# A change to a kernel

A Trainium2 kernel in Tile for eight cores. Each change is traced through the code before it is run; then its result is given, and at the end why.

## The inputs

From the reference program:

~~~python
D_MODEL = 1024
BATCH = 1
SEQ = 256
DEPTH = 2
PLE_DIM = 256
D_FF = 2752
M_HEADS = 4
M_HEAD_DIM = 256
M_WIDTH = M_HEADS * M_HEAD_DIM
M_CHUNK = 64
CONV_K = 4
A_Q_HEADS = 16
A_KV_HEADS = 4
A_HEAD_DIM = 64
A_GROUP = A_Q_HEADS // A_KV_HEADS
A_WIDTH = A_Q_HEADS * A_HEAD_DIM
A_KV_WIDTH = A_KV_HEADS * A_HEAD_DIM
WINDOW = 128
A_BLOCK = 128
EPS = 1e-6
N_IN = 4 * M_WIDTH + 2 * M_HEADS + A_WIDTH + 2 * A_KV_WIDTH + 2 * D_MODEL
kernel_name = "hybrid_mlstm_swa_macaron_ple"
_drawn_inputs = setup_float32
def setup_float32(seed: int = 0) -> dict:
    key = jax.random.key(0)
    ks = jax.random.split(key, 32)
    def w(k, fan_in, fan_out, scale=1.0):
        return jax.random.normal(k, (DEPTH, fan_in, fan_out), jnp.float32) * (scale * fan_in ** -0.5)
    def gain(k, n):
        return 1.0 + 0.05 * jax.random.normal(k, (DEPTH, n), jnp.float32)
    f_bias = jnp.linspace(3.0, 6.0, M_HEADS, dtype=jnp.float32)[None, :] + 0.1 * jax.random.normal(ks[10], (DEPTH, M_HEADS), jnp.float32)
    return {
        "x": jax.random.normal(ks[0], (BATCH, SEQ, D_MODEL), jnp.float32),
        "p": jax.random.normal(ks[1], (DEPTH, BATCH, SEQ, PLE_DIM), jnp.float32),
        "ffn1_norm": gain(ks[2], D_MODEL),
        "ffn1_w_gate": w(ks[3], D_MODEL, D_FF),
        "ffn1_w_up": w(ks[4], D_MODEL, D_FF),
        "ffn1_w_down": w(ks[5], D_FF, D_MODEL, 0.5),
        "mix_norm": gain(ks[6], D_MODEL),
        "w_in": w(ks[7], D_MODEL, N_IN),
        "m_conv_w": jax.random.normal(ks[8], (DEPTH, CONV_K, 2 * M_WIDTH), jnp.float32) * (CONV_K ** -0.5),
        "m_conv_b": 0.02 * jax.random.normal(ks[9], (DEPTH, 2 * M_WIDTH), jnp.float32),
        "m_igate_b": 0.1 * jax.random.normal(ks[11], (DEPTH, M_HEADS), jnp.float32),
        "m_fgate_b": f_bias,
        "m_out_norm": gain(ks[12], M_WIDTH),
        "a_q_norm": gain(ks[13], A_HEAD_DIM),
        "a_k_norm": gain(ks[14], A_HEAD_DIM),
        "a_sinks": 0.5 * jax.random.normal(ks[15], (DEPTH, A_Q_HEADS), jnp.float32),
        "w_branch_m": w(ks[16], M_WIDTH, D_MODEL),
        "w_branch_a": w(ks[17], A_WIDTH, D_MODEL),
        "w_out": w(ks[18], D_MODEL, D_MODEL, 0.5),
        "ffn2_norm": gain(ks[19], D_MODEL),
        "ffn2_w_gate": w(ks[20], D_MODEL, D_FF),
        "ffn2_w_up": w(ks[21], D_MODEL, D_FF),
        "ffn2_w_down": w(ks[22], D_FF, D_MODEL, 0.5),
        "ple_norm": gain(ks[23], D_MODEL),
        "ple_gate_w": w(ks[24], D_MODEL, D_MODEL),
        "ple_proj_w": w(ks[25], PLE_DIM, D_MODEL, 0.5),
    }
def setup_float32(seed=0):
    import zlib
    import numpy as np
    out = dict(_drawn_inputs(seed))
    spreads = {}
    factors = {'ffn1_norm': 3.786,
     'mix_norm': 3.174,
     'm_conv_b': 46.192,
     'm_igate_b': 200.0,
     'm_out_norm': 5.676,
     'a_q_norm': 8.0,
     'a_k_norm': 8.0,
     'a_sinks': 56.852,
     'ffn2_norm': 4.157,
     'ple_norm': 37.663}
    for name, (base, spread) in spreads.items():
        noise = np.random.default_rng([zlib.crc32(name.encode()), seed]).standard_normal(out[name].shape)
        drawn = base * np.exp(spread * noise) if base else spread * noise
        out[name] = __import__('jax').numpy.asarray(drawn.astype(out[name].dtype))
    for name, factor in factors.items():
        out[name] = (out[name] * factor).astype(out[name].dtype)
    return out
def setup_inputs():
    return {k: jnp.asarray(v).astype(jnp.bfloat16) for k, v in setup_float32(0).items()}
~~~

## The kernel

This version passes the check below. Parts that the changes do not touch are left out, as marked.

~~~python
import math
import concourse.bass as bass
from concourse import mybir
BF = mybir.dt.bfloat16
HF = mybir.dt.float16
F32 = mybir.dt.float32
AF = mybir.ActivationFunctionType
ALU = mybir.AluOpType
AX = mybir.AxisListType
GROUP = [list(range(8))]
ALL = ("core_a", "core_b", "hbm")
PAIR = ("core_a", "core_b")
P = 128
T = 256
KC = 8
EPS = 1e-6
HALF = (slice(0, 128), slice(128, 256))
def input_shard_spec():
    return {
        "ffn1_w_gate": (None, None, ALL),
        "ffn1_w_up": (None, None, ALL),
        "ffn1_w_down": (None, ALL, None),
# ... lines 23 to 38 left out
def kernel(tc, ins, outs):
    nc = tc.nc
    pid = nc.sync.partition_id()
    head = nc.sync.snap(pid // 2)
    with (
        tc.sbuf_pool(name="const", bufs=1) as cp,
        tc.sbuf_pool(name="wts", bufs=1) as wp,
        tc.sbuf_pool(name="exch", bufs=1) as xp,
        tc.sbuf_pool(name="work", bufs=2) as kp,
        tc.psum_pool(name="ps", bufs=1) as pp,
    ):
        Kernel(tc, nc, ins, outs, pid, head, cp, wp, xp, kp, pp).run()
class Kernel:
    def __init__(self, tc, nc, ins, outs, pid, head, cp, wp, xp, kp, pp):
        self.tc, self.nc, self.ins, self.outs = tc, nc, ins, outs
        self.pid, self.head = pid, head
        self.cp, self.wp, self.xp, self.kp, self.pp = cp, wp, xp, kp, pp
    def const(self, name, shape, dt):
        return self.cp.tile(shape, dt, name=name, tag=name)
    def work(self, name, shape, dt, bufs=2):
        if name in ("it", "ft", "ab", "lf", "nm"):
            return self.kp.tile(shape, dt, name=name, tag="rowf", bufs=3)
        if name in ("am", "d2", "hm", "ma", "mm", "tp", "pls", "gz"):
            return self.kp.tile(shape, dt, name=name, tag="f32", bufs=4)
        if name in ("hb", "ho"):
            return self.kp.tile(shape, dt, name=name, tag={"hb": "hg", "ho": "sq"}[name], bufs=2)
        if name in ("aqk", "ar", "tg", "asq", "qn", "act", "hmb", "ha", "mg", "e2"):
            bufs = 1
        return self.kp.tile(shape, dt, name=name, tag=name, bufs=bufs)
    def psA(self, name, dt=F32, shape=None):
        return self.pp.tile(shape or [P, 512], dt, name=name, tag="A", bufs=4)
    def psB(self, name, dt=F32, shape=None):
        return self.pp.tile(shape or [P, 512], dt, name=name, tag="B", bufs=3)
    def psS(self, name, dt=F32, shape=None):
        return self.pp.tile(shape or [P, 512], dt, name=name, tag="S", bufs=1)
# ... lines 74 to 103 left out
    def table(self, name):
        self.nc.scalar.preload_act_table_set({"silu": "silu_and_others", "ln": "natural_log_exp_and_others"}[name])
    def mm(self, *a, **k):
        self.last = self.nc.tensor.matmul(*a, **k)
        return self.last
    def warm(self, n):
        if n <= 0:
            return
        pw = self.psS("wm")
        for _ in range(n):
            self.nc.tensor.matmul(pw[:], self.wz[:, 0:P], self.wz[:], start=True, stop=True)
    def emit(self, gate):
        key, cost, fn = self.queue.pop(0)
        d = fn()
        if gate is not None:
            self.tc.add_manual_dep(d.ins, gate.ins.name, mybir.DependencyInfo(mybir.DependencyClass.Sync, mybir.DependencyReason.DATA), reason="weight load pacing")
        return cost
    def pump(self, us, gate=None):
        self.credit = min(self.credit + us, 6.0)
        while self.queue and self.credit > 0.5 * self.queue[0][1]:
            self.credit -= self.emit(gate or self.last)
    def need(self, nm, L):
        while any(q[0] == (nm, L) for q in self.queue):
            self.emit(self.last)
        return self.W[{"mix": "mix", "pps": "ple", "f1d": "f1", "f2d": "f2"}.get(nm[:3], nm), L]
    def plan(self):
        nc, ins = self.nc, self.ins
        pid, head = self.pid, self.head
        self.W, self.queue, self.credit = {}, [], 0.0
        W = self.W
        def lazy(key, name, shape, bufs=2):
            def get():
                d = W.setdefault(key, {})
                if name not in d:
                    d[name] = self.wtile(name, shape, bufs)
                return d[name]
            return get
        def add(key, cost, out, src):
            self.queue.append((key, cost, lambda: nc.sync.dma_start(out=out(), in_=src())))
        def ffn(L, nm, key):
            step = 4 if (key, L) == ("f1", 0) else 2
            key = (key, L)
            wg, wu, wd = lazy(key, "wg", [P, KC, 344]), lazy(key, "wu", [P, KC, 344]), lazy(key, "wd", [P, 3, 1024])
            for t, n in ((wg, "_w_gate"), (wu, "_w_up")):
                for k in range(0, KC, step):
                    add(key, 0.26 * step, lambda t=t, k=k: t()[:, k : k + step, :], lambda n=n, k=k: ins[nm + n][L].rearrange("(k p) f -> p k f", p=P)[:, k : k + step, :])
            d = ins[nm + "_w_down"]
# ... lines 151 to 156 left out
        def mix(L):
            key = ("mix", L)
            win = ins["w_in"]
            def sub(n):
                return ("mix" + n, L)
            def sl(s, t, c0, off, n, cost, ks=(0, 8)):
                add(sub(s), cost, lambda: t()[:, ks[0] : ks[1], c0 : c0 + n], lambda: win[L, :, bass.ds(off, n)].rearrange("(k p) f -> p k f", p=P)[:, ks[0] : ks[1], :])
            qk = lazy(key, "wqk", [P, KC, 256])
            for o in range(2):
                sl("qk", qk, o * P, pid * P + o * 1024, P, 1.4)
            aqk = lazy(key, "waqk", [P, KC, 256])
            sl("aqk", aqk, 0, pid * P + 4104, P, 1.4)
            t = lazy(key, "wifr", [P, KC, 8])
            add(sub("if"), 0.45, lambda: t()[:], lambda: win[L, :, 4096:4104].rearrange("(k p) f -> p k f", p=P))
            g = lazy(key, "wgt", [P, KC, 384])
            sl("aqj", aqk, 128, head * 64 + 5128, 64, 0.8)
            v = lazy(key, "wv", [P, KC, 320])
            for k in (0, 4):
                sl("v", v, 0, pid * P + 2048, P, 0.73, (k, k + 4))
# ... lines 176 to 178 left out
            for k in (0, 4):
                sl("o", g, 0, pid * P + 3072, P, 0.73, (k, k + 4))
            b = lazy(key, "wb", [P, 3, KC, P])
            half = ((0, 4), (4, 8))
            def br(o, n):
                for k, e in half:
                    add(sub("b"), 0.73, lambda k=k, e=e: b()[:, o, k:e], lambda k=k, e=e: ins[n][L].rearrange("(k p) f -> p k f", p=P)[:, k:e, :])
# ... lines 186 to 192 left out
        def ple(L):
            key = ("ple", L)
            wg, wp, pn = lazy(key, "wpg", [P, KC, P]), lazy(key, "wpp", [P, 2, P]), lazy(key, "pn", [P, 2, T])
            kp = ("pps", L)
            add(kp, 0.4, lambda: pn()[:], lambda: ins["p"][L, 0].rearrange("(a p) f -> p a f", p=P))
            add(kp, 0.4, lambda: wp()[:], lambda: ins["ple_proj_w"][L].rearrange("(k p) f -> p k f", p=P))
            def rest():
                for k in (0, 4):
                    add(key, 0.73, lambda k=k: wg()[:, k : k + 4], lambda k=k: ins["ple_gate_w"][L].rearrange("(k p) f -> p k f", p=P)[:, k : k + 4])
            return rest
        for L in range(2):
# ... lines 204 to 208 left out
    def share(self, L, name, shape, dt, init=None, bufs=1):
        key = (L, name)
        if key not in self.shared:
            t = self.work(name, shape, dt, bufs=bufs)
            if init is not None:
                init(t)
            self.shared[key] = t
        return self.shared[key]
# ... lines 217 to 259 left out
    def masks(self):
        nc = self.nc
        self.maskT = self.const("maskT", [P, P], BF)
        nc.gpsimd.memset(self.maskT[:], 0.0)
        nc.gpsimd.affine_select(self.maskT[:], self.maskT[:], pattern=[[1, P]], compare_op=ALU.is_ge, fill=-1e30, base=0, channel_multiplier=-1)
        self.maskA = self.const("maskA", [P, 2, P], BF)
        nc.gpsimd.memset(self.maskA[:], 0.0)
        nc.gpsimd.affine_select(self.maskA[:, 0, :], self.maskA[:, 0, :], pattern=[[1, P]], compare_op=ALU.is_gt, fill=-1e30, base=0, channel_multiplier=-1)
        nc.gpsimd.affine_select(self.maskA[:, 1, :], self.maskA[:, 1, :], pattern=[[-1, P]], compare_op=ALU.is_ge, fill=-1e30, base=0, channel_multiplier=1)
    def exchange_tiles(self):
        xp = self.xp
        n = 3
        self.hT = [xp.tile([P, KC, T], HF, name=f"hT{i}", tag=f"hT{i}") for i in range(n)]
        self.st = [xp.tile([8, T], BF, name=f"st{i}", tag=f"st{i}") for i in range(n)]
        self.a2a = [xp.tile([P, KC, T], HF, name=f"a2a{i}", tag=f"a2a{i}") for i in range(2)]
        self.hmG = xp.tile([P, KC, T], HF, name="hmG", tag="hmG")
        self.haG = xp.tile([P, KC, T], HF, name="haG", tag="haG")
        self.mgG = xp.tile([P, KC, T], HF, name="mgG", tag="mgG")
        self.qkG = xp.tile([P, 8, 2, T], HF, name="qkG", tag="qkG")
        self.outG = xp.tile([P, 2, KC, P], BF, name="outG", tag="outG")
        return [t[:] for t in [*self.hT, *self.st, *self.a2a, self.hmG, self.haG, self.mgG, self.qkG, self.outG]]
    def sem(self):
        s = self.cc.sems[self.sem_i]
        self.sem_i += 1
        return s
    def gather(self, dst, src, pat="R p f -> S p R f", **kw):
        s = self.sem()
        kw = kw or {"repeat": pat}
        inc = self.cc.remote_dma_broadcast_einops(dst, src, remote_sem=s, **kw)
        self.cc.wait_inc(s, inc, acquire=[dst])
    def load_x(self):
        nc = self.nc
        x = self.ins["x"]
        self.xa = self.kp.tile([P, 2, 1024], BF, name="xa", tag="dn", bufs=1)
        for a in range(2):
            nc.sync.dma_start(out=self.xa[:, a, :], in_=x[0, a * P : (a + 1) * P, :])
        self.xo = self.const("xo", [P, 2, P], BF)
        self.prow = self.const("prow", [10, P], BF)
        self.frow = self.const("frow", [8, P], BF)
        ins = self.ins
        nc.scalar.dma_start(out=self.frow[:], in_=ins["ffn1_norm"][0].rearrange("(k p) -> k p", p=P))
        self.crow = self.const("crow", [10, 2 * P], BF)
    def pool_params(self):
        nc, ins = self.nc, self.ins
        for i, n in enumerate(("mix_norm", "ffn2_norm", "ple_norm", "m_out_norm")):
            nc.gpsimd.dma_start(out=self.prow[2 + 2 * i : 4 + 2 * i, :], in_=ins[n][:, :])
        self.arow = self.const("arow", [4, P], BF)
        for i, n in enumerate(("a_q_norm", "a_k_norm")):
            nc.gpsimd.dma_start(out=self.arow[2 * i : 2 * i + 2, 0:64], in_=ins[n][:, :])
        self.sinkb = self.const("sink_b", [P, 4], BF)
        nc.gpsimd.dma_start(out=self.sinkb[:], in_=ins["a_sinks"][:, :].flatten()[None, :].to_broadcast([P, 4]))
        self.gbb = self.const("gb_b", [1, 4], BF)
        nc.gpsimd.dma_start(out=self.gbb[:, 0:2], in_=ins["m_igate_b"][:, :].rearrange("l o -> o l"))
        nc.gpsimd.dma_start(out=self.gbb[:, 2:4], in_=ins["m_fgate_b"][:, :].rearrange("l o -> o l"))
    def early_params(self):
        nc, ins = self.nc, self.ins
        nc.sync.dma_start(out=self.prow[0:2, :], in_=ins["ffn1_norm"][:, bass.ds(self.pid * P, P)])
        nc.sync.dma_start(out=self.xo[:], in_=ins["x"][0, :, bass.ds(self.pid * P, P)].rearrange("(a p) f -> p a f", p=P))
    def late_params(self):
        nc, ins = self.nc, self.ins
        for o in range(2):
            nc.sync.dma_start(out=self.crow[0:8, o * P : (o + 1) * P], in_=ins["m_conv_w"][:, :, bass.ds(self.pid * P + o * 1024, P)].rearrange("l j c -> (l j) c"))
            nc.sync.dma_start(out=self.crow[8:10, o * P : (o + 1) * P], in_=ins["m_conv_b"][:, bass.ds(self.pid * P + o * 1024, P)])
    def first_input(self):
        nc = self.nc
        xT = self.xT = self.hT[2]
        self.warm(7)
        self.gf = self.const("gf", [P, 8], F32)
        pw = self.psS("pgf", BF, [P, 8])
        nc.tensor.transpose(pw[:], self.frow[:], self.ident[0:8, 0:8])
        nc.vector.tensor_copy(self.gf[:], pw[:])
        self.xms = self.const("xms", [P, 2], F32)
        self.table("silu")
        junk = self.kp.tile([P, 1024], BF, name="junk", tag="sc", bufs=2)
        for a in range(2):
            nc.scalar.activation(junk[:], self.xa[:, a, :], AF.Square, scale=1.0 / 32, accum_out=self.xms[:, a : a + 1])
        for half in range(2):
            pt = self.psA("xtp", BF, [P, 4, T])
            for a in range(2):
                for k in range(4):
                    kk = half * 4 + k
                    nc.tensor.transpose(pt[:, k, a * P : (a + 1) * P], self.xa[:, a, kk * P : (kk + 1) * P], self.ident[:])
            for k in range(4):
                kk = half * 4 + k
                if kk in (4, 6):
                    nc.scalar.activation(xT[:, kk, :], pt[:, k, :], AF.Copy, scale=self.gf[:, kk : kk + 1])
                else:
                    nc.vector.tensor_scalar(xT[:, kk, :], pt[:, k, :], self.gf[:, kk : kk + 1], None, ALU.mult)
    def params_a(self):
        nc = self.nc
        pw = self.psB("pgp", BF, [P, 16])
        nc.tensor.transpose(pw[:, 0:10], self.prow[:], self.ident[0:10, 0:10])
        pt = self.psB("pt", BF, [P, T])
        for a in range(2):
            nc.tensor.transpose(pt[:, a * P : (a + 1) * P], self.xo[:, a, :], self.ident[:])
        self.gp = self.const("gp", [P, 10], F32)
        nc.vector.tensor_copy(self.gp[:], pw[:, 0:10])
        nc.vector.tensor_copy(self.h[:], pt[:])
        self.gph = self.const("gph", [P, 8], F32)
        nc.vector.tensor_scalar(self.gph[:], self.gp[:, 0:8], 0.5, None, ALU.mult)
    def params_b(self):
        nc = self.nc
        pc = self.psA("pcw", BF, [P, 2, 16])
        for i in range(2):
            nc.tensor.transpose(pc[:, i, 0:10], self.crow[:, i * P : (i + 1) * P], self.ident[0:10, 0:10])
        self.cwp = self.const("cwp", [P, 2, 10], F32)
        nc.vector.tensor_copy(self.cwp[:], pc[:, :, 0:10])
    def params_c(self):
        nc = self.nc
        pw = self.psS("pga", BF, [P, 16])
        nc.tensor.transpose(pw[:, 10:14], self.arow[:], self.ident[0:4, 0:4])
        self.ga = self.const("ga", [P, 4], F32)
        nc.vector.tensor_copy(self.ga[:], pw[:, 10:14])
        self.gaa = self.const("gaa", [64, 2], F32)
        nc.vector.tensor_tensor(self.gaa[:], self.ga[0:64, 0:2], self.ga[0:64, 2:4], ALU.mult)
    def pool_consts(self):
        nc = self.nc
        self.ghead = nc.gpsimd.snap(nc.gpsimd.partition_id() // 2)
        nc.gpsimd.tensor_copy(self.arow[:, 64:128], self.arow[:, 0:64])
        self.sink = self.const("sink", [P, 4], F32)
        nc.gpsimd.tensor_copy(self.sink[:], self.sinkb[:])
        self.nsink = self.const("nsink", [P, 4], F32)
        nc.gpsimd.tensor_scalar(self.nsink[:], self.sink[:], -1.0, None, ALU.mult)
        self.gb = self.const("gb", [1, 4], F32)
        nc.gpsimd.tensor_copy(self.gb[:], self.gbb[:])
    def conv_diag(self, L):
        nc = self.nc
        dg = self.wp.tile([P, 2, 4, P], BF, name="dg", tag="dg", bufs=1)
        for i in range(2):
            for j in range(4):
                nc.vector.tensor_scalar(dg[:, i, j, :], self.ident[:], self.cwp[:, i, 4 * L + j : 4 * L + j + 1], None, ALU.mult)
        return dg
    def wtile(self, name, shape, bufs):
        return self.wp.tile(shape, BF, name=name, tag=name, bufs=bufs)
    def pre_h(self, gi):
        if gi is None:
            return None
        hgp = self.work("hgp", [P, T], F32, bufs=1)
        self.nc.vector.tensor_scalar(hgp[:], self.h[:], self.gp[:, gi : gi + 1], None, ALU.mult)
        return hgp
    def send_h(self, x, src, hgp, gi):
        nc = self.nc
        ts = HALF[x]
        i = self.hi % 3
        hg = self.work("hg", [P, P], HF)
        self.hg = nc.vector.scalar_tensor_tensor(hg[:], src, self.gph[:, gi : gi + 1], hgp[:, ts], ALU.mult, ALU.add)
        self.gather(self.hT[i][:, :, ts], hg[:])
        nc.vector.scalar_tensor_tensor(self.h[:, ts], src, 0.5, self.h[:, ts], ALU.mult, ALU.add)
        sq = self.work("sq", [P, P], BF)
        self.sqi = nc.scalar.activation(sq[:], self.h[:, ts], AF.Square)
        self.hi += x
        return sq, i
    def send_st(self, x, sq):
        nc = self.nc
        ts = HALF[x]
        sq, i = sq
        ps = self.psS("pst", F32, [1, P])
        nc.tensor.matmul(ps[:], self.ones[:, 0:1], sq[:], start=True, stop=True)
        row = self.work("row", [1, P], BF)
        nc.scalar.activation(row[:], ps[:], AF.Copy)
        self.gather(self.st[i][:, ts], row[:], pat="R p f -> S (R p) f")
    def defer(self, x, sq):
        self.pend.append((x, sq))
    def flush(self):
        for x, sq in self.pend:
            self.send_st(x, sq)
        self.pend = []
    def recv(self):
        i = (self.hi - 1) % 3
        return self.hT[i], self.st[i]
    def rstd_col(self, x, st, k=1.0):
        nc = self.nc
        rcol = self.work("rcol", [P, 1], F32, bufs=4)
        vc = self.work("vc", [P, 1], F32)
        if st is None:
            nc.vector.tensor_scalar(vc[:], self.xms[:, x : x + 1], EPS, None, ALU.add)
        else:
            ps = self.psA("pcol", F32, [P, 1])
            self.mm(ps[:], st[:, HALF[x]], self.inv_d[:], start=True, stop=True)
            nc.vector.tensor_scalar(vc[:], ps[:], k, k * EPS, ALU.mult, ALU.add)
        nc.gpsimd.tensor_tensor(rcol[:], vc[:], self.nhalf[:, 0:1], ALU.pow)
        return rcol
    def rstd_from(self, ps, k):
        nc = self.nc
        rcol = self.work("rcol", [P, 1], F32, bufs=4)
        vc = self.work("vc", [P, 1], F32)
        nc.vector.tensor_scalar(vc[:], ps[:], k, k * EPS, ALU.mult, ALU.add)
        nc.gpsimd.tensor_tensor(rcol[:], vc[:], self.nhalf[:, 0:1], ALU.pow)
        return rcol
    def ffn(self, L, nm, gnext):
# ... lines 450 to 458 left out
        act = self.work("act", [P, 3, T], HF)
        def proj(wt, x, tag, pump, mid=None):
            ps = (self.psB if wt is wg else self.psA)(tag, F32, [P, 344])
            for k in range(KC):
                self.mm(ps[:], hT[:, k, HALF[x]], wt[:, k, :], start=(k == 0), stop=(k == 7))
                if k == 3:
                    if mid is not None:
                        mid()
                    if x == 0:
                        self.flush()
                    if (nm, L) != ("f1", 0):
                        self.pump(pump)
            return ps
        def glu(pg, pu, rcol):
            sg = self.work("sg", [P, 344], HF)
            nc.scalar.activation(sg[:], pg[:], AF.Silu, scale=rcol[:])
            at = self.work("t1", [P, 344], HF)
            nc.vector.scalar_tensor_tensor(at[:], pu[:], rcol[:], sg[:], ALU.mult, ALU.mult)
            return at
        def turn(x, at):
            ts = HALF[x]
            pt = self.psB("ptr", HF, [P, 3, P])
            for m in range(3):
                mw = 128 if m < 2 else 88
                nc.tensor.transpose(pt[0:mw, m, :], at[:, m * P : m * P + mw], self.identh[:])
            nc.vector.tensor_copy(act[:, 0:2, ts], pt[:, 0:2, :])
            nc.scalar.activation(act[0:88, 2, ts], pt[0:88, 2, :], AF.Copy)
        if nm == "f2":
            self.pump(2.1)
        pg0 = proj(wg, 0, "pgg", 2.1 if nm == "f1" else 0.0)
        rc = []
        pu0 = proj(wu, 0, "pgu", 2.0, lambda: rc.append(self.rstd_col(0, st)))
        r0 = rc[0]
        a0 = glu(pg0, pu0, r0)
        pg1 = proj(wg, 1, "pgg", 2.0)
        r1 = self.rstd_col(1, st)
        turn(0, a0)
        pu1 = proj(wu, 1, "pgu", 0.5 if nm == "f2" else 1.2)
        a1 = glu(pg1, pu1, r1)
        dn = self.work("dn", [P, 2, KC, P], HF, 1)
        wd = self.need(nm + "d", L)["wd"]
        def evac(x, c, pd, eng):
            out = dn[:, x, 4 * c : 4 * c + 4, :].rearrange("p a f -> p (a f)")
            if eng is nc.vector:
                return nc.vector.tensor_copy(out, pd[:])
            return nc.scalar.activation(out, pd[:], AF.Copy)
        if (nm, L) == ("f1", 0):
            self.pool_consts()
        for x in range(2):
            ts = HALF[x]
            pd = [self.psA(f"pd{i}", F32, [P, 512]) for i in range(2)]
            for c in range(2):
# ... lines 511 to 535 left out
        self.warm(2)
        self.hop("po", lambda x, k: (a2a[:, k, HALF[x]], self.identh[:]), hgp, gnext, pump=0.73 if nm == "f1" else 0.0)
    def hop(self, name, operands, hgp, gnext, late=False, pump=0.0):
        sq, sq0 = None, None
        for x in range(2):
            po = self.psB(name, F32, [P, P])
            for k in range(KC):
                lhs, rhs = operands(x, k)
                self.mm(po[:], lhs, rhs, start=(k == 0), stop=(k == 7))
# ... lines 545 to 555 left out
    def prep_mix(self, L):
        nc = self.nc
        self.need("mixif", L)
        self.need("mixaqk", L)
        w = self.need("mixaqj", L)
        head = self.ghead
        nc.gpsimd.memset(w["waqk"][:, :, 192:256], 0.0)
        for i in range(2):
            nc.gpsimd.tensor_copy(w["waqk"][:, :, 192 + 32 * i : 193 + 32 * i], w["wifr"][:, :, bass.ds(head + 4 * i, 1)])
    def mix(self, L, gnext):
        nc = self.nc
        hT, st = self.recv()
        w = self.need("mixaqk", L)
        Ls = slice(L, L + 1)
        W = lambda n, s, d, b=2: self.work(n, s, d, bufs=b)
        z = W("z", [P, 2, T + 3], HF, 1)
# ... lines 572 to 580 left out
        tg = W("tg", [P, 3, T], HF)
        def proj(ps, wt, c0, ks=range(KC)):
            for k in ks:
                self.mm(ps, wt[:, k, c0 : c0 + P], hT[:, k, :], start=(k == 0), stop=(k == 7))
        def gmm(i, ps):
            pg = ps("pg3", F32, [P, T])
            proj(pg[:], w["wgt"], i * P)
            return pg
        def gmu(i, pg):
            nc.vector.tensor_tensor(gz[:, i, :], pg[:], R[:], ALU.mult)
        def gev(i):
            nc.scalar.activation(tg[:, i, :], gz[:, i, :], AF.Tanh, scale=0.5)
        self.need("mixqk", L)
        pzs = [self.psB("pz", F32, [P, T]) for i in range(2)]
        paq = [None, None]
        rcol = W("rcol2", [P, 2], F32)
        vc = W("vc2", [P, 2], F32)
        asq = W("asq", [P, 2, T], BF)
        qn = W("qn", [64, 2, T], HF)
        R = W("R", [P, T], F32, 1)
        def part(ps, wt, c0, x, ks=range(KC)):
            for k in ks:
                self.mm(ps[:, HALF[x]], wt[:, k, c0 : c0 + P], hT[:, k, HALF[x]], start=(k == 0), stop=(k == 7))
        def stat(x):
            pcol = self.psA("pcol", F32, [P, 1])
            self.mm(pcol[:], st[:, HALF[x]], self.inv_d[:], start=True, stop=True)
            nc.vector.tensor_scalar(vc[:, x : x + 1], pcol[:], EPS, None, ALU.add)
        def rsq(x):
            nc.gpsimd.tensor_tensor(rcol[:, x : x + 1], vc[:, x : x + 1], self.nhalf[:, 0:1], ALU.pow)
        def spread(x):
            self.mm(pr[:, HALF[x]], rcol[:, x : x + 1].to_broadcast([P, P]), self.identf[:], start=True, stop=True)
        self.prep_mix(L)
        part(pzs[0], w["wqk"], 0, 0)
        stat(0)
        self.flush()
        rsq(0)
        dg = self.conv_diag(L)
        part(pzs[1], w["wqk"], P, 0)
        self.credit = 0.0
        self.pump(5.0 - 0.8 * L, self.sqi)
        part(pzs[0], w["wqk"], 0, 1)
        stat(1)
        rsq(1)
        pr = self.psS("pr", F32, [P, T])
        spread(0)
        hgp = self.pre_h(gnext)
        part(pzs[1], w["wqk"], P, 1)
        zc = W("zc", [P, 2, T], F32, 1)
        for i in range(2):
            nc.vector.tensor_copy(zc[:, i, :], pzs[i][:])
        paq = [self.psA("paq", F32, [P, T]) for i in range(2)]
        for k in range(KC):
            self.mm(paq[1][:], w["waqk"][:, k, P : 2 * P], hT[:, k, :], start=(k == 0), stop=(k == 7))
            if k == 3:
                spread(1)
        nc.scalar.activation(asq[:, 1, :], paq[1][:], AF.Square)
        for i in range(2):
            nc.vector.tensor_tensor(z[:, i, 3 : 3 + T], zc[:, i, :], pr[:], ALU.mult)
        nc.scalar.activation(R[:], pr[:], AF.Copy)
        ift = W("ift", [33, T], F32, 1)
        nc.vector.tensor_tensor(ift[:], paq[1][64:97, :], R[64:97], ALU.mult)
        self.need("mixv", L)
        ft = W("ft", [1, T], F32)
        nc.vector.tensor_scalar(ft[:], ift[32:33, :], self.gb[:, 2 + L : 3 + L], None, ALU.add)
        ab = W("ab", [1, T], F32)
        nc.vector.scalar_tensor_tensor(ab[:], ft[:], -1.0, ft[:], ALU.mult, ALU.max)
        nc.vector.tensor_scalar(ft[:], ft[:], 0.0, None, ALU.min)
        nc.vector.tensor_scalar(ift[0:1, :], ift[0:1, :], self.gb[:, Ls], None, ALU.add)
        for i in range(2):
            pcv = self.psB("pcv", F32, [P, T])
            for j in range(4):
                self.mm(pcv[:], dg[:, i, j, :], z[:, i, j : j + T], start=(j == 0), stop=(j == 3))
            nc.scalar.activation(qk[:, i, :], pcv[:], AF.Silu, bias=self.cb(L, i))
        proj(paq[0][:], w["waqk"], 0)
        for e in range(2):
            es = slice(e * 64, (e + 1) * 64)
            nc.vector.tensor_tensor(qn[:, e, :], paq[0][es, :], R[es, :], ALU.mult)
        qsq = W("qsq", [64, 2, T], BF, 1)
        nc.vector.tensor_tensor(qsq[:], qn[:], qn[:], ALU.mult)
        if L == 0:
            self.params_c()
        kr = W("kr", [64, T], F32, 1)
        nc.vector.tensor_scalar(kr[:], paq[1][0:64, :], self.gaa[:, Ls], None, ALU.mult)
        pss = self.psB("pss", F32, [P, T])
        self.mm(pss[:], self.eps8[:], st[:], start=True, stop=False)
        self.mm(pss[:], self.blk[:], asq[:, 1, :], start=False, stop=True)
        self.pump(3.5)
        self.table("ln")
        self.gather(self.qkG[:].rearrange("p r i t -> p r (i t)"), qk[:].rearrange("p i t -> p (i t)"))
        nc.scalar.activation(ab[:], ab[:], AF.Exp, scale=-1.0)
        nc.scalar.activation(ab[:], ab[:], AF.Ln, bias=1.0)
        def vproj(a):
            pv = self.psB("pv", F32, [P, 320])
            for k in range(KC):
                self.mm(pv[:], hT[:, k, HALF[a]], w["wv"][:, k, :], start=(k == 0), stop=(k == 7))
            return pv
        pvs = [vproj(0)]
        ar = W("ar", [64, T], F32)
        nc.scalar.activation(ar[:], pss[0:64, :], AF.Ln, bias=self.eps2[0:64, :])
        nc.scalar.activation(ar[:], ar[:], AF.Exp, scale=-0.5)
        nc.scalar.activation(v[:, 0, :], pvs[0][:], AF.Copy, scale=rcol[:, 0:1])
        prq = self.psS("prq", F32, [P, 2, 2])
        for a in range(2):
            for e in range(2):
                self.mm(prq[:, a, e : e + 1], qsq[:, e, HALF[a]], self.blk[0:64, 0:1], start=True, stop=True, skip_group_check=True)
        rq = W("rq", [P, 2, 2], F32)
        nc.scalar.activation(rq[:], prq[:], AF.Ln, bias=self.epsc[:])
        nc.scalar.activation(rq[:], rq[:], AF.Exp, scale=-0.5, bias=self.lnsc[:])
        nrq = W("nrq", [P, 2, 2], F32)
        self.pump(1.5)
        pscs = []
        def psc_mask(a):
            psc = self.psA("psc", F32, [P, 2, (a + 1) * P])
            pscs.append(psc)
            mk = self.maskA[:, 1 - a : 2, :]
            for e in range(2):
                self.mm(psc[:, e, :], self.ident[:], mk, start=(e == 0), stop=False, skip_group_check=True)
        pG = self.psA("pG", F32, [P, 3, P])
        for i in (0, 2):
            self.mm(pG[:, i, :], self.ident[:], self.maskT[:], start=(i == 0), stop=False, skip_group_check=True)
        psc_mask(0)
        psc_mask(1)
        pvs.append(vproj(1))
        nc.scalar.activation(v[:, 1, :], pvs[1][:], AF.Copy, scale=rcol[:, 1:2])
        self.pump(2.0)
        nc.vector.tensor_tensor_scan(rB[:], ft[:], ab[:], 0.0, ALU.add, ALU.subtract)
        nc.vector.tensor_tensor(rcm[0:1, :], ift[0:1, :], rB[:], ALU.subtract)
        nc.vector.tensor_tensor_scan(rgo[32:33, :], self.onerow[:], rcm[0:1, :], 0.0, ALU.mult, ALU.max)
        nc.gpsimd.tensor_tensor(kn[:], kr[:], ar[:], ALU.mult)
        nc.gpsimd.tensor_scalar(nrq[:], rq[:], -1.0, None, ALU.mult)
        nm = W("nm", [1, T], F32)
        nc.gpsimd.tensor_copy(nm[:], rgo[32:33, :])
        nc.gpsimd.tensor_tensor(nm[:], nm[:], rB[:], ALU.add)
        nc.gpsimd.tensor_scalar(nm[:], nm[:], -28.0, None, ALU.max)
        def psc_mm(a):
            for e in range(2):
                self.mm(pscs[a][:, e, :], qn[:, e, HALF[a]], kn[:, 0 : (a + 1) * P], start=False, stop=True, skip_group_check=True)
        psc_mm(0)
        psc_mm(1)
        for i, (a, b) in enumerate(((0, 0), (0, 1), (1, 1))):
            self.mm(pG[:, i, :], rcm[:, HALF[a]], rgo[:, HALF[b]], start=False, stop=True, skip_group_check=True)
        pSs, Pms = [], []
        for x in range(2):
            pS = self.psB("pS", F32, [P, 2, P])
            for j in range(x + 1):
                self.mm(pS[:, j, :], qk[:, 1, HALF[j]], qk[:, 0, HALF[x]], start=(j == 0), stop=False, skip_group_check=True)
            pSs.append(pS)
        mate = bass.ds(self.mate, 1)
        for x in range(2):
            for j in range(x + 1):
                self.mm(pSs[x][:, j, :], self.qkG[:, mate, 1, HALF[j]].squeeze(1), self.qkG[:, mate, 0, HALF[x]].squeeze(1), start=False, stop=True, skip_group_check=True)
        self.need("mixo", L)
        scs = {}
        def soft(a):
            nk = a + 1
            psc = pscs[a]
            mx = W("mx", [P, 2], F32)
            nc.vector.tensor_reduce(mx[:], psc[:], AX.X, ALU.max)
            cols = slice(2 * L, 2 * L + 2)
            nmx = W("nmx", [P, 2], F32)
            for e in range(2):
                nc.vector.scalar_tensor_tensor(nmx[:, e : e + 1], mx[:, e : e + 1], nrq[:, a, e : e + 1], self.nsink[:, 2 * L + e : 2 * L + e + 1], ALU.mult, ALU.min)
            es_ = W("es_", [P, 2], F32)
            nc.vector.tensor_tensor(es_[:], self.sink[:, cols], nmx[:], ALU.add)
            pe = W("pe", [P, 2, nk * P], HF)
            rs = W("rs", [P, 2], F32)
            scs[a] = (nk, pe, rs, es_)
            softs[a] = (psc, nmx)
        softs = {}
        def soft_exp(a, e):
            nk, pe, rs, es_ = scs[a]
            psc, nmx = softs[a]
            nc.scalar.activation(pe[:, e, :], psc[:, e, :], AF.Exp, bias=nmx[:, e : e + 1], scale=rq[:, a, e : e + 1], accum_out=rs[:, e : e + 1])
        def soft_sink(a):
            es_ = scs[a][3]
            nc.scalar.activation(es_[:], es_[:], AF.Exp)
        soft(0)
        soft_exp(0, 0)
        soft_exp(0, 1)
        soft(1)
        am = W("am3", [P, 3, P], F32, 1)
        nc.scalar.activation(am[:], pG[:], AF.Exp)
        soft_sink(0)
        e2 = W("e2", [1, T], BF)
        nc.scalar.activation(e2[:], nm[:], AF.Exp, scale=-2.0, bias=self.lneps[:])
        self.pump(2.0)
        for x in range(2):
            Pm = W("Pm", [P, 2, P], HF)
            nc.vector.scalar_tensor_tensor(Pm[:, 0 : x + 1, :], pSs[x][:, 0 : x + 1, :], 0.0625, am[:, x : 2 * x + 1, :], ALU.mult, ALU.mult)
            Pms.append(Pm)
        pTs = {}
        def probs(a):
            nk, pe, rs, es_ = scs[a]
            dr = W("dr", [P, 2, P], HF)
            for e in range(2):
                nc.vector.tensor_scalar(dr[:, e, :], self.identh[:], rs[:, e : e + 1], None, ALU.mult)
            pTs[a] = (nk, pe, dr)
        def probs_tr(a):
            nk, pe, dr = pTs[a]
            ptp = [ps("ptp", F32, [P, 2, P]) for ps in (self.psB, self.psA)]
            for e in range(2):
                for n in range(nk):
                    self.mm(ptp[e][:, n, :], pe[:, e, n * P : (n + 1) * P], dr[:, e, :], start=(n == 0), stop=(n == a), skip_group_check=True)
            pTs[a] = (nk, ptp)
        def probs_out(a):
            nk, ptp = pTs[a]
            pT = W("pT", [P, 2, 2, P], HF)
            if a == 0:
                for e in range(2):
                    nc.vector.tensor_copy(pT[:, e, 0, :], ptp[e][:, 0, :])
            else:
                nc.vector.tensor_copy(pT[:, 0], ptp[0][:])
                nc.scalar.activation(pT[:, 1], ptp[1][:], AF.Copy)
            pTs[a] = (nk, pT)
        soft_exp(1, 0)
        pg0 = self.psB("pg3", F32, [P, T])
        proj(pg0[:], w["wgt"], 0, range(4))
        hms, sqns, d2s, pns = [], [], [], []
        for x in range(2):
            Pm = Pms[x]
            pn = self.psA("pn", F32, [P, 3, P])
            for i in range(3):
                for j in range(x + 1):
                    lhs = v[:, j, i * P : (i + 1) * P] if i < 2 else self.ones[:]
                    self.mm(pn[:, i, :], lhs, Pm[:, j, :], start=(j == 0), stop=(j == x))
            sqn = W("sqn", [P, 2, P], BF)
            nc.scalar.activation(sqn[:], pn[:, 0:2, :], AF.Square, scale=1.0 / 16)
            d2 = W("d2", [P, P], F32)
            nc.scalar.activation(d2[:], pn[:, 2, :], AF.Square, scale=1e-3)
            pns.append(pn)
            sqns.append(sqn)
            d2s.append(d2)
        proj(pg0[:], w["wgt"], 0, range(4, KC))
        nc.vector.tensor_tensor(gz[:, 0, :], pg0[:], R[:], ALU.mult)
        soft_exp(1, 1)
        eo = W("eo", [P, T], F32, 1)
        nc.scalar.activation(eo[:], gz[:, 0, :], AF.Exp, scale=-1.0)
        nc.scalar.activation(eo[:], eo[:], AF.Ln, bias=1.0)
        soft_sink(1)
        hmb = W("hmb", [P, 2, P], HF)
        for x in range(2):
            pq = self.psB("pq", F32, [P, 2, P])
            self.mm(pq[:, 1, :], self.onerowb[:], e2[:, HALF[x]], start=True, stop=True, skip_group_check=True)
            for i in range(2):
                self.mm(pq[:, 0, :], self.ones[:], sqns[x][:, i, :], start=False, stop=(i == 1), skip_group_check=True)
            d2 = d2s[x]
            nc.vector.tensor_tensor(d2[:], d2[:], pq[:, 1, :], ALU.max)
            nc.vector.scalar_tensor_tensor(d2[:], d2[:], 1e-19, pq[:, 0, :], ALU.max, ALU.add)
            nc.scalar.activation(d2[:], d2[:], AF.Ln)
            if x == 0:
                nc.scalar.activation(eo[:], eo[:], AF.Exp, scale=-1.0)
            nc.scalar.activation(d2[:], d2[:], AF.Exp, scale=-0.5)
        self.rs_fin(*scs[0][2:])
        probs(0)
        self.table("silu")
        self.need("mixg", L)
        pg2 = gmm(2, self.psA)
        probs_tr(0)
        pg1 = gmm(1, self.psB)
        ha = W("ha", [P, 2, P], HF)
        def hm_mul(x):
            hm1 = W("hm1", [P, P], F32)
            nc.vector.scalar_tensor_tensor(hm1[:], pns[x][:, 0, :], self.gp[:, 8 + L : 9 + L], eo[:, HALF[x]], ALU.mult, ALU.mult)
            hms.append(hm1)
        def attend(a):
            nk, pT = pTs[a]
            pha = self.psB("pha", F32, [P, P])
            for e in range(2):
                for n in range(nk):
                    self.mm(pha[e * 64 : (e + 1) * 64, :], v[:, n, 256:320], pT[:, e, n, :], start=(n == 0), stop=(n == nk - 1))
            return pha
        def ha_out(a, pha):
            self.hag = nc.vector.tensor_copy(ha[:, a, :], pha[:])
            self.gather(self.haG[:, :, HALF[a]], ha[:, a, :])
        def bm(x):
            pm = self.psB("pm", F32, [P, P])
            for k in range(KC):
                self.mm(pm[:], w["wb"][:, 0, k, :], self.hmG[:, k, HALF[x]], start=(k == 0), stop=(k == 7))
            return pm
        probs_out(0)
        hm_mul(0)
        hm_mul(1)
        pha = attend(0)
        ptl = self.ple_tr(L)
        self.hm_out(0, hmb, hms[0], d2s[0])
        self.hm_out(1, hmb, hms[1], d2s[1])
        ha_out(0, pha)
        self.rs_fin(*scs[1][2:])
        probs(1)
        self.need("mixb", L)
        self.warm(3)
        probs_tr(1)
        probs_out(1)
        gmu(1, pg1)
        pms = [bm(0)]
        pha = attend(1)
        pms.append(bm(1))
        gmu(2, pg2)
        gev(1)
        gev(2)
        ha_out(1, pha)
        self.credit = 0.0
        self.pump(1.0, self.hag)
        mms = []
        for x in range(2):
            mm = W("mm", [P, P], F32)
            nc.vector.scalar_tensor_tensor(mm[:], tg[:, 1, HALF[x]], 1.0, pms[x][:], ALU.add, ALU.mult)
            mms.append(mm)
        plT = self.kp.tile([P, 2, T], BF, name="plT", tag="asq", bufs=1)
        nc.vector.tensor_copy(plT[:], ptl[:])
        mg = W("mg", [P, 2, P], HF)
        for x in range(2):
            ts = HALF[x]
            pa = self.psB("pa", F32, [P, P])
            for k in range(KC):
                self.mm(pa[:], w["wb"][:, 1, k, :], self.haG[:, k, ts], start=(k == 0), stop=(k == 7))
            ma = W("ma", [P, P], F32)
            self.warm(2 - 2 * x)
            nc.vector.scalar_tensor_tensor(ma[:], tg[:, 2, ts], 1.0, pa[:], ALU.add, ALU.mult)
            mgi = nc.vector.tensor_tensor(mg[:, x, :], mms[x][:], ma[:], ALU.add)
            self.gather(self.mgG[:, :, ts], mg[:, x, :])
            self.credit = 0.0
            self.pump(0.5, mgi)
        self.ple_proj(L, plT)
        self.warm(2)
        self.hop("po2", lambda x, k: (w["wb"][:, 2, k, :], self.mgG[:, k, HALF[x]]), hgp, gnext, True, 0.5)
    def rs_fin(self, rs, es_):
        self.nc.vector.tensor_tensor(rs[:], rs[:], es_[:], ALU.add)
        self.nc.vector.reciprocal(rs[:], rs[:])
    def hm_out(self, x, hmb, hm1, d2):
        self.nc.vector.tensor_tensor(hmb[:, x, :], hm1[:], d2[:], ALU.mult)
        self.gather(self.hmG[:, :, HALF[x]], hmb[:, x, :])
    def cb(self, L, i):
        return self.cwp[:, i, 8 + L : 9 + L]
    def ple_tr(self, L):
        nc = self.nc
        w = self.need("pps", L)
        wp, pn = w["wpp"], w["pn"]
        ptp = self.psA("pltp", BF, [P, 2, T])
        for f in range(2):
            for a in range(2):
                nc.tensor.transpose(ptp[:, f, a * P : (a + 1) * P], pn[:, a, f * P : (f + 1) * P], self.ident[:])
        return ptp
    def ple_proj(self, L, pT):
        nc = self.nc
        wp = self.W["ple", L]["wpp"]
        pl = self.psB("pl", F32, [P, 2, P])
        for x in range(2):
            for f in range(2):
                self.mm(pl[:, x, :], pT[:, f, HALF[x]], wp[:, f, :], start=(f == 0), stop=(f == 1))
        pls = self.pls = self.kp.tile([P, 2, P], HF, name="plsb", tag="plsb", bufs=1)
        nc.vector.tensor_copy(pls[:], pl[:])
    def ple(self, L, gnext):
# ... lines 934 to 937 left out
        pgs = [None, None]
        def proj(x, ks):
            if ks[0] == 0:
                pgs[x] = self.psB("plg", F32, [P, P])
            for k in ks:
                self.mm(pgs[x][:], hT[:, k, HALF[x]], wg[:, k, :], start=(k == 0), stop=(k == 7))
        def turn(t2):
            pt = self.psB("ptl", HF, [P, P])
            nc.tensor.transpose(pt[:], t2[:], self.identh[:])
            return pt
        def squash(x, rcol):
            tp = self.work("tp", [P, P], F32)
            nc.scalar.activation(tp[:], pgs[x][:], AF.Tanh, scale=rcol[:])
            return tp
        def mix(x, tp):
            t2 = self.work("t2", [P, P], HF if gnext is not None else F32)
            nc.vector.scalar_tensor_tensor(t2[:], tp[:], 1.0, pls[:, x, :], ALU.add, ALU.mult)
            return t2
        proj(0, range(0, 4))
        r0 = self.rstd_col(0, st, 4.0)
        proj(0, range(4, 8))
        self.flush()
        hgp = self.pre_h(gnext)
        t0 = mix(0, squash(0, r0))
        if gnext is None:
            pht = self.psA("pht", F32, [P, 2, P])
            for x in range(2):
                nc.tensor.transpose(pht[:, x, :], self.h[:, HALF[x]], self.identf[:])
        self.warm(1)
        proj(1, range(0, 4))
        if gnext is None:
            r1 = self.rstd_col(1, st, 4.0)
            proj(1, range(4, 8))
            self.finish(0, t0, pht)
            self.finish(1, mix(1, squash(1, r1)), pht)
            return
        p0 = turn(t0)
        ps1 = self.psA("pcol", F32, [P, 1])
        self.mm(ps1[:], st[:, HALF[1]], self.inv_d[:], start=True, stop=True)
        proj(1, range(4, 8))
        tp1 = squash(1, self.rstd_from(ps1, 4.0))
        s0 = self.send_h(0, p0[:], hgp, gnext)
# ... lines 980 to 986 left out
    def finish(self, x, t2, pht):
        nc = self.nc
        ho = self.work("ho", [P, P], BF)
        nc.vector.scalar_tensor_tensor(ho[:], t2[:], 0.5, pht[:, x, :], ALU.mult, ALU.add)
        self.gather(self.outG[:, x, :, :], ho[:])
        nc.sync.dma_start(out=self.outs[0][0, HALF[x], :], in_=self.outG[:, x, :, :].rearrange("p r f -> p (r f)"))
~~~

## The check

Each version is built for the chip and then run in the instruction-level simulator with its race detector on. The run must end, and the outputs must be finite and agree with the reference within bounds. A version can fail by a data race, a semaphore race, a deadlock, NaN or inf, wrong values, a read of memory that it has not written, or a refusal by the build. The simulator fills memory that was never written with NaN and refuses most reads of bytes that still belong to an earlier tile. Tile gives a tile its slot at its first write; tiles of one tag take their slots in the order in which the code first writes them, while other ready work may be reordered; a deadlock over slots is found when the kernel is built.

## Change 1, to the kernel above

~~~diff
--- before.py
+++ after.py
@@ -633,10 +633,14 @@
             self.mm(paq[1][:], w["waqk"][:, k, P : 2 * P], hT[:, k, :], start=(k == 0), stop=(k == 7))
             if k == 3:
                 spread(1)
+        if L == 0:
+            self.params_c()
         nc.scalar.activation(asq[:, 1, :], paq[1][:], AF.Square)
         for i in range(2):
             nc.vector.tensor_tensor(z[:, i, 3 : 3 + T], zc[:, i, :], pr[:], ALU.mult)
         nc.scalar.activation(R[:], pr[:], AF.Copy)
+        kr = W("kr", [64, T], F32, 1)
+        nc.scalar.activation(kr[:], paq[1][0:64, :], AF.Copy, scale=self.gaa[:, Ls])
         ift = W("ift", [33, T], F32, 1)
         nc.vector.tensor_tensor(ift[:], paq[1][64:97, :], R[64:97], ALU.mult)
         self.need("mixv", L)
@@ -657,10 +661,6 @@
             nc.vector.tensor_tensor(qn[:, e, :], paq[0][es, :], R[es, :], ALU.mult)
         qsq = W("qsq", [64, 2, T], BF, 1)
         nc.vector.tensor_tensor(qsq[:], qn[:], qn[:], ALU.mult)
-        if L == 0:
-            self.params_c()
-        kr = W("kr", [64, T], F32, 1)
-        nc.vector.tensor_scalar(kr[:], paq[1][0:64, :], self.gaa[:, Ls], None, ALU.mult)
         pss = self.psB("pss", F32, [P, T])
         self.mm(pss[:], self.eps8[:], st[:], start=True, stop=False)
         self.mm(pss[:], self.blk[:], asq[:, 1, :], start=False, stop=True)
@@ -754,13 +754,10 @@
         def soft_sink(a):
             es_ = scs[a][3]
             nc.scalar.activation(es_[:], es_[:], AF.Exp)
+        am = W("am3", [P, 3, P], F32, 1)
+        nc.scalar.activation(am[:], pG[:], AF.Exp)
         soft(0)
         soft_exp(0, 0)
-        soft_exp(0, 1)
-        soft(1)
-        am = W("am3", [P, 3, P], F32, 1)
-        nc.scalar.activation(am[:], pG[:], AF.Exp)
-        soft_sink(0)
         e2 = W("e2", [1, T], BF)
         nc.scalar.activation(e2[:], nm[:], AF.Exp, scale=-2.0, bias=self.lneps[:])
         self.pump(2.0)
@@ -768,6 +765,7 @@
             Pm = W("Pm", [P, 2, P], HF)
             nc.vector.scalar_tensor_tensor(Pm[:, 0 : x + 1, :], pSs[x][:, 0 : x + 1, :], 0.0625, am[:, x : 2 * x + 1, :], ALU.mult, ALU.mult)
             Pms.append(Pm)
+        soft(1)
         pTs = {}
         def probs(a):
             nk, pe, rs, es_ = scs[a]
@@ -792,9 +790,12 @@
                 nc.vector.tensor_copy(pT[:, 0], ptp[0][:])
                 nc.scalar.activation(pT[:, 1], ptp[1][:], AF.Copy)
             pTs[a] = (nk, pT)
-        soft_exp(1, 0)
+        def hm_mul(x):
+            hm1 = W("hm1", [P, P], F32)
+            nc.vector.scalar_tensor_tensor(hm1[:], pns[x][:, 0, :], self.gp[:, 8 + L : 9 + L], eo[:, HALF[x]], ALU.mult, ALU.mult)
+            hms.append(hm1)
         pg0 = self.psB("pg3", F32, [P, T])
-        proj(pg0[:], w["wgt"], 0, range(4))
+        proj(pg0[:], w["wgt"], 0, range(3))
         hms, sqns, d2s, pns = [], [], [], []
         for x in range(2):
             Pm = Pms[x]
@@ -810,13 +811,12 @@
             pns.append(pn)
             sqns.append(sqn)
             d2s.append(d2)
-        proj(pg0[:], w["wgt"], 0, range(4, KC))
+        proj(pg0[:], w["wgt"], 0, range(3, KC))
         nc.vector.tensor_tensor(gz[:, 0, :], pg0[:], R[:], ALU.mult)
-        soft_exp(1, 1)
+        soft_exp(0, 1)
         eo = W("eo", [P, T], F32, 1)
         nc.scalar.activation(eo[:], gz[:, 0, :], AF.Exp, scale=-1.0)
         nc.scalar.activation(eo[:], eo[:], AF.Ln, bias=1.0)
-        soft_sink(1)
         hmb = W("hmb", [P, 2, P], HF)
         for x in range(2):
             pq = self.psB("pq", F32, [P, 2, P])
@@ -830,6 +830,14 @@
             if x == 0:
                 nc.scalar.activation(eo[:], eo[:], AF.Exp, scale=-1.0)
             nc.scalar.activation(d2[:], d2[:], AF.Exp, scale=-0.5)
+        soft_sink(0)
+        soft_exp(1, 0)
+        soft_exp(1, 1)
+        soft_sink(1)
+        hm_mul(0)
+        hm_mul(1)
+        self.hm_out(0, hmb, hms[0], d2s[0])
+        self.hm_out(1, hmb, hms[1], d2s[1])
         self.rs_fin(*scs[0][2:])
         probs(0)
         self.table("silu")
@@ -838,10 +846,6 @@
         probs_tr(0)
         pg1 = gmm(1, self.psB)
         ha = W("ha", [P, 2, P], HF)
-        def hm_mul(x):
-            hm1 = W("hm1", [P, P], F32)
-            nc.vector.scalar_tensor_tensor(hm1[:], pns[x][:, 0, :], self.gp[:, 8 + L : 9 + L], eo[:, HALF[x]], ALU.mult, ALU.mult)
-            hms.append(hm1)
         def attend(a):
             nk, pT = pTs[a]
             pha = self.psB("pha", F32, [P, P])
@@ -858,12 +862,8 @@
                 self.mm(pm[:], w["wb"][:, 0, k, :], self.hmG[:, k, HALF[x]], start=(k == 0), stop=(k == 7))
             return pm
         probs_out(0)
-        hm_mul(0)
-        hm_mul(1)
         pha = attend(0)
         ptl = self.ple_tr(L)
-        self.hm_out(0, hmb, hms[0], d2s[0])
-        self.hm_out(1, hmb, hms[1], d2s[1])
         ha_out(0, pha)
         self.rs_fin(*scs[1][2:])
         probs(1)
~~~

### Trace

1. The hunks in order.
 - `params_c()` moves up behind `spread(1)`. It touches tag S (one buffer), `ga` and `gaa`.
 - `kr` moves up and goes from VectorE `tensor_scalar` to a ScalarE Copy with `scale=self.gaa[:, Ls]`. It reads `paq[1]`.
 - `am` (Exp of `pG`) moves before `soft(0)`. `soft_exp(0,1)`, `soft(1)`, `soft_sink(0)` and `soft_exp(1,*)` move later.
 - The `pg0` projection splits 3/5 instead of 4/4.
 - `hm_mul` and `hm_out` move before `rs_fin` of half 0; `hm_out` issues gathers into `hmG`.

2. Can `params_c` run so early? `pw = self.psS("pga", ...)` shares tag S, `bufs=1`, with `pr`. `pr` is filled by `spread(0)` and `spread(1)`, and its readers, the two `z` multiplies and `R`, now stand after the transpose into `pga`. So `pga` must wait for readers that come later in the code.

3. Is that a cycle? `pga` needs the release of `pr`, which needs `z[0]`, `z[1]` and `R`. `z` needs `zc` and `pr`; `R` needs `pr`. None needs `pga`, `ga`, `gaa` or `kr`. In strict code order VectorE would put the `ga` copy ahead of `z` and close a loop. But slots are given at first write and other ready work may be reordered: the `ga` copy is not ready, while `z` is. On ScalarE `R` stands ahead of `kr` anyway. The order in tag S stays `pr`, `pga`, `prq`. No dependency cycle, though this leans on the scheduler.

4. Sources for `params_c`: `arow` columns 0:64 come from `pool_params`, and 64:128 from `pool_consts`, called in the first `ffn` as `if (nm, L) == ("f1", 0)`. The call order in `run` is left out; the old place, a few lines lower in the same `mix`, needed the same bytes. At L=1 `gaa` persists in a bufs=1 const.

5. Is the new `kr` legal? Input is PSUM F32, output SBUF F32 `[64, T]`, scale a `[64,1]` F32 column on partitions 0-63, matching the operand. The Trainium skill's ScalarE page allows a per-partition pointer scale, so the value is again `paq1 * gaa`. `kr` is written before `kn` reads it. Copy runs under the silu set, as the existing `R` Copy does.

6. Tag A, four slots. First writes: `paq[1]`, `paq[0]`, `pG`, `psc0`, `psc1`, `pn0`, `pn1`, `pg2`, `ptp`. `psc1` takes a `paq` slot, freed by `asq`, `kr`, `ift` or by `qn`, all earlier. `pn0` takes the other. `pn1` needs a fifth: `pG` is freed by `am`, earlier in code. Then `psc0`, `psc1`, `pn0`, `pn1` fill the tag. `pg2` needs `psc0`, whose last reader `soft_exp(0,1)` precedes it. The rest follow `soft_exp(1,1)` and `hm_mul`. Closed.

7. Tag B, three slots: `pS0`, `pS1`, `pg0`, then `pq0`, `pq1`. The two `Pm` products free the `pS` pair, and they need only `am`, now earlier. `pg0` is freed by the `gz` multiply before `ptp[0]`. No cycle.

8. Does the split of `pg0` hurt accumulation? k runs 0,1,2 then 3..7, with start at k=0 and stop at k=7, while `pn` groups use other tiles. The PSUM page's `first_mm` clears only its own bank, so the partial sum remains.

9. Softmax completeness. Half 0: `soft`, `soft_exp(0,0)`, `soft_exp(0,1)`, `soft_sink(0)`, then `rs_fin`. Half 1: `soft(1)`, both exps and the sink, then its `rs_fin`. Each `rs` column and each `es_` is written before `rs_fin`. `mx`, `nmx`, `pe`, `rs`, `es_` have two buffers for two halves. All Exp and Ln precede `self.table("silu")`.

10. `hm_mul` reads `pns`, `eo` and appends to `hms`. The name is bound by `hms, sqns, d2s, pns = [], ...` before the first call; `eo` has its last Exp at x=0, and each `d2` its final Exp, before `hm_out`. `hmb` exists too.

11. Semaphores: `sem()` counts by call. The order stays `qkG`, `hmG` 0, `hmG` 1, `haG` 0, `haG` 1, `mgG`, alike on every core. At L=1 overwriting `hmG` still follows receipt of other cores' L=0 `mgG` data, which depends on their `bm` reads. The `f32` first-write order, `d2`, `d2`, then `mm`, `mm`, `ma`, `ma`, is unchanged.

12. No fault found. The riskiest new access is the `pga` write into the slot of `pr`; it closes because `z` and `R` depend on nothing from `params_c`. The forecast is a pass, the remaining danger being a slot deadlock there.

Verdict before the run: it passes the check (chance of passing: 77 in 100).

### Result

The version deadlocked.

~~~text
concourse.bass_interp.DeadlockException: Deadlock detected!
Tile pga_535 (needed by I-536, InstMatmult from kernel.py::370) is waiting for a slot of tag 'S' of pool 'ps' (bufs=1); all of that tag's slots are held by pr_509.
If the tiles on a line above must be live at the same time, raise bufs= for their tag or give some of them another tag.
Core 0, ins I-538, InstTensorCopy from kernel.py::372 deadlocked waiting for instruction I-536, InstMatmult from kernel.py::370 to complete in instruction I-538
Core 0, ins I-540, InstTensorTensor from kernel.py::374 deadlocked waiting for instruction I-538, InstTensorCopy from kernel.py::372 to complete in instruction I-540
Core 0, ins I-542, InstTensorTensor from kernel.py::640 deadlocked waiting for instruction I-540, InstTensorTensor from kernel.py::374 to start in instruction I-542
Core 0, ins I-543, InstTensorTensor from kernel.py::640 deadlocked waiting for instruction I-542, InstTensorTensor from kernel.py::640 to start in instruction I-543
Core 0, ins I-544, InstActivation from kernel.py::641 deadlocked waiting for instruction I-543, InstTensorTensor from kernel.py::640 to complete in instruction I-544
Core 0, ins I-546, InstActivation from kernel.py::643 deadlocked waiting for instruction I-540, InstTensorTensor from kernel.py::374 to complete in instruction I-546
Core 0, ins I-546, InstActivation from kernel.py::643 deadlocked waiting for instruction I-544, InstActivation from kernel.py::641 to start in instruction I-546
Core 0, ins I-548, InstTensorTensor from kernel.py::645 deadlocked waiting for instruction I-544, InstActivation from kernel.py::641 to complete in instruction I-548
Core 0, ins I-548, InstTensorTensor from kernel.py::645 deadlocked waiting for instruction I-546, InstActivation from kernel.py::643 to complete in instruction I-548
Core 0, ins I-548, InstTensorTensor from kernel.py::645 deadlocked w
~~~

## Trying a fix

Step 3 of the trace drew this loop but dismissed it by relying on the scheduler. The message shows that VectorE keeps its code order. `pga_535` (I-536) waits for the only slot of tag S, held by `pr_509`. The `ga` copy I-538 waits for I-536, and the `gaa` product I-540 for I-538. The two `z` products, I-542 and I-543, wait behind I-540, and `R`, I-544, waits for I-543. Those three are the readers that must release `pr`. `kr` (I-546) and `ift` (I-548) are victims; the message is cut there. The fault is the moved `params_c()` line. It must stand after all three readers of `pr` and before `kr` reads `gaa`, so the place between `R` and `kr` serves and leaves both moves early. `prq`, the next printed tile of tag S in `mix`, follows the readers of `pga`.

~~~diff
--- before.py
+++ after.py
@@ -634,10 +634,10 @@
             if k == 3:
                 spread(1)
-        if L == 0:
-            self.params_c()
         nc.scalar.activation(asq[:, 1, :], paq[1][:], AF.Square)
         for i in range(2):
             nc.vector.tensor_tensor(z[:, i, 3 : 3 + T], zc[:, i, :], pr[:], ALU.mult)
         nc.scalar.activation(R[:], pr[:], AF.Copy)
+        if L == 0:
+            self.params_c()
         kr = W("kr", [64, T], F32, 1)
         nc.scalar.activation(kr[:], paq[1][0:64, :], AF.Copy, scale=self.gaa[:, Ls])
~~~

Both `z` products and `R` now precede the `ga` copy, so `pr` is released without anything from `params_c`; `pga`, `ga`, `gaa` and then `kr` follow. Nothing new is allocated. The first fault may have hidden one in the moved softmax, but recounting finds tag A's four slots and tag B's three released by earlier instructions on each engine. The left-out lines and the earlier `hmG` gathers leave some risk; a pass is likely. Chance of passing: 88 in 100.

The patched version passed the check.

The run confirms that moving `params_c()` behind `R` breaks the loop and that no second fault was hidden; the patched version was not run on a chip. The patch cures the fault for the check. It gives up part of the early move, as `params_c()` again stands behind both `z` products and `R`. The try's "must stand after all three readers of `pr`" is too strict. `R` runs on ScalarE, where `params_c()` has no instruction, so a place between the `z` products and `R` closes no loop in the printed code. Calling `params_c()` just before `pr` is first written looks possible too. Neither place was tested.

## Why change 1 failed

The readers of the tile that holds the only slot of tag `S` must not wait for anything that depends on the tile waiting for that slot, and queue order on an engine counts as such a wait where, as here on VectorE, the engine keeps its written order. The message's "to start" edges show VectorE keeping the written order. Before the change `params_c()` stood below both `z` multiplies and the `R` copy, so its own VectorE instructions could not stand in front of them.

On a chip. The build stops while the instructions are being ordered, so no program exists and nothing reaches a chip.

The trace in hindsight. Step 3 went wrong. It asked the right question and saw that "In strict code order VectorE would put the `ga` copy ahead of `z` and close a loop", then dismissed it because "other ready work may be reordered". It assumed the scheduler would lift `z` over the `ga` copy; "may" promises no such thing.

Step 12 repeated the error by saying that the risk "closes because `z` and `R` depend on nothing from `params_c`": that covers data only, and leaves out the order of the engine.

Step 6 counts its slots rightly: with `pG`, `psc0`, `psc1` and `pn0` live, `pn1` takes `pG`'s slot. Its list leaves out the `pcol` tiles, which come earlier in tag `A`, and the later `pltp`; that does not affect the result, and the patched version passed with those slots unchanged.

To carry over. When the first write of a tile is moved above readers that must release its slot, check whether anything that depends on the new tile now stands in an engine's queue in front of one of those readers, or in front of something they need. Where the engine keeps its written order, do not count on reordering to break the loop.
